# A change to a kernel

A Trainium2 kernel in Tile for eight cores. Each change is traced through the code before it is run; then its result is given, and at the end why.

## The reference

~~~python
import jax, jax.numpy as jnp
from jax import lax
import numpy as np
D_MODEL = 2048
BATCH = 1
SEQ = 256
DEPTH = 2
N_A_LAYERS = DEPTH // 2
N_B_LAYERS = DEPTH - N_A_LAYERS
POOL_WINDOWS = (2, 4, 8, 16)
N_POOL_GROUPS = len(POOL_WINDOWS)
POOL_GROUP_DIM = D_MODEL // N_POOL_GROUPS
HEAD_DIM = 128
N_HEADS = D_MODEL // HEAD_DIM
Q_BLOCK = 128
N_GROUPS = 4
EXPERTS_PER_GROUP = 4
N_EXPERTS = N_GROUPS * EXPERTS_PER_GROUP
TOP_K_IN_GROUP = 2
D_FF_EXPERT = D_MODEL // 4
EPS = 1e-6
kernel_name = "hybrid_pool_stickbreak_hmoe"
def rmsnorm(x, g):
    xf = x.astype(jnp.float32)
    y = xf * lax.rsqrt(jnp.mean(xf * xf, axis=-1, keepdims=True) + EPS)
    return (y * g.astype(jnp.float32)).astype(x.dtype)
def pool_mixer(x, pool_w, pool_scale):
    B, S, D = x.shape
    xf = x.reshape(B, S, N_POOL_GROUPS, POOL_GROUP_DIM).astype(jnp.float32)
    csum = jnp.cumsum(xf, axis=1)
    pos = jnp.arange(S)
    outs = []
    for gi, w in enumerate(POOL_WINDOWS):
        c = csum[:, :, gi]
        c_prev = jnp.pad(c, ((0, 0), (w, 0), (0, 0)))[:, :S]
        cnt = jnp.minimum(pos + 1, w).astype(jnp.float32)[None, :, None]
        outs.append((c - c_prev) / cnt - xf[:, :, gi])
    pooled = jnp.stack(outs, axis=2).astype(x.dtype)
    y = jnp.einsum("bsgc,gcd->bsgd", pooled, pool_w).reshape(B, S, D)
    return y * pool_scale
def head_rms(x, g):
    xf = x.astype(jnp.float32)
    y = xf * lax.rsqrt(jnp.mean(xf * xf, axis=-1, keepdims=True) + EPS)
    return (y * g.astype(jnp.float32)).astype(x.dtype)
def shared_kv(h, kv_norm, w_kv, k_norm):
    B, S, D = h.shape
    kv = rmsnorm(h, kv_norm) @ w_kv
    k, v = jnp.split(kv, 2, axis=-1)
    k = head_rms(k.reshape(B, S, N_HEADS, HEAD_DIM), k_norm)
    v = v.reshape(B, S, N_HEADS, HEAD_DIM)
    return k.transpose(0, 2, 1, 3), v.transpose(0, 2, 1, 3)
def stick_breaking(q, k, v):
    S = q.shape[2]
    scale = HEAD_DIM ** -0.5
    outs = []
    for b0 in range(0, S, Q_BLOCK):
        n_k = b0 + Q_BLOCK
        qb = q[:, :, b0:n_k]
        kb = k[:, :, :n_k]
        vb = v[:, :, :n_k]
        z = jnp.einsum("bhqd,bhkd->bhqk", qb, kb).astype(jnp.float32) * scale
        t_pos = b0 + jnp.arange(Q_BLOCK)
        s_pos = jnp.arange(n_k)
        causal = s_pos[None, :] < t_pos[:, None]
        log_keep = jnp.where(causal, jax.nn.log_sigmoid(-z), 0.0)
        after = lax.cumsum(log_keep, axis=3, reverse=True) - log_keep
        a = jnp.where(causal, jnp.exp(jax.nn.log_sigmoid(z) + after), 0.0)
        outs.append(jnp.einsum("bhqk,bhkd->bhqd", a.astype(vb.dtype), vb))
    return jnp.concatenate(outs, axis=2)
def stick_breaking_layer(x, k, v, w_q, q_norm, w_o):
    B, S, D = x.shape
    q = head_rms((x @ w_q).reshape(B, S, N_HEADS, HEAD_DIM), q_norm)
    o = stick_breaking(q.transpose(0, 2, 1, 3), k, v)
    return o.transpose(0, 2, 1, 3).reshape(B, S, D) @ w_o
def hier_moe(x, w_grp, b_grp, w_rt, b_rt, w_gate, w_up, w_down):
    B, S, D = x.shape
    T = B * S
    xt = x.reshape(T, D)
    grp_logits = (xt @ w_grp + b_grp).astype(jnp.float32)
    grp_prob = jax.nn.softmax(grp_logits, axis=-1)
    g_idx = jnp.argmax(grp_logits, axis=-1)
    g_w = jnp.take_along_axis(grp_prob, g_idx[:, None], axis=-1)
    exp_logits = (jnp.einsum("td,gde->tge", xt, w_rt) + b_rt).astype(jnp.float32)
    sel = jnp.take_along_axis(exp_logits, g_idx[:, None, None], axis=1)[:, 0]
    top_v, top_i = lax.top_k(sel, TOP_K_IN_GROUP)
    top_w = jax.nn.softmax(top_v, axis=-1) * g_w
    within = jnp.sum(jax.nn.one_hot(top_i, EXPERTS_PER_GROUP, dtype=jnp.float32)
                     * top_w[..., None], axis=1)
    gate = (jax.nn.one_hot(g_idx, N_GROUPS, dtype=jnp.float32)[:, :, None]
            * within[:, None, :]).reshape(T, N_EXPERTS).astype(x.dtype)
    h = jax.nn.silu(jnp.einsum("td,edf->tef", xt, w_gate)) * jnp.einsum("td,edf->tef", xt, w_up)
    y = jnp.einsum("tef,efd->td", h * gate[:, :, None], w_down)
    return y.reshape(B, S, D)
def setup_float32(seed: int = 0) -> dict:
    key = jax.random.key(0)
    ks = jax.random.split(key, 20)
    f32 = jnp.float32
    D, C, HD, F = D_MODEL, POOL_GROUP_DIM, HEAD_DIM, D_FF_EXPERT
    def nrm(k, shape, fan_in):
        return jax.random.normal(k, shape, f32) * fan_in ** -0.5
    def gain(k, shape):
        return 1.0 + 0.05 * jax.random.normal(k, shape, f32)
    return {
        "x": jax.random.normal(ks[0], (BATCH, SEQ, D), f32),
        "norm_mix": gain(ks[1], (DEPTH, D)),
        "norm_ffn": gain(ks[2], (DEPTH, D)),
        "pool_w": nrm(ks[3], (N_A_LAYERS, N_POOL_GROUPS, C, C), C),
        "pool_scale": gain(ks[4], (N_A_LAYERS, D)),
        "kv_norm": gain(ks[5], (D,)),
        "w_kv": nrm(ks[6], (D, 2 * D), D),
        "k_norm": gain(ks[7], (HD,)),
        "w_q": nrm(ks[8], (N_B_LAYERS, D, D), D),
        "q_norm": gain(ks[9], (N_B_LAYERS, HD)),
        "w_o": nrm(ks[10], (N_B_LAYERS, D, D), D),
        "moe_w_grp": nrm(ks[11], (DEPTH, D, N_GROUPS), D),
        "moe_b_grp": 0.01 * jax.random.normal(ks[12], (DEPTH, N_GROUPS), f32),
        "moe_w_rt": nrm(ks[13], (DEPTH, N_GROUPS, D, EXPERTS_PER_GROUP), D),
        "moe_b_rt": 0.01 * jax.random.normal(ks[14], (DEPTH, N_GROUPS, EXPERTS_PER_GROUP), f32),
        "moe_w_gate": nrm(ks[15], (DEPTH, N_EXPERTS, D, F), D),
        "moe_w_up": nrm(ks[16], (DEPTH, N_EXPERTS, D, F), D),
        "moe_w_down": nrm(ks[17], (DEPTH, N_EXPERTS, F, D), F),
    }
def reference_float32(x, norm_mix, norm_ffn, pool_w, pool_scale, kv_norm, w_kv, k_norm,
              w_q, q_norm, w_o, moe_w_grp, moe_b_grp, moe_w_rt, moe_b_rt,
              moe_w_gate, moe_w_up, moe_w_down):
    h = x
    k = v = None
    for i in range(DEPTH):
        if i < N_A_LAYERS:
            h = h + pool_mixer(rmsnorm(h, norm_mix[i]), pool_w[i], pool_scale[i])
        else:
            j = i - N_A_LAYERS
            if j == 0:
                k, v = shared_kv(h, kv_norm, w_kv, k_norm)
            h = h + stick_breaking_layer(rmsnorm(h, norm_mix[i]), k, v,
                                         w_q[j], q_norm[j], w_o[j])
        h = h + hier_moe(rmsnorm(h, norm_ffn[i]), moe_w_grp[i], moe_b_grp[i],
                         moe_w_rt[i], moe_b_rt[i], moe_w_gate[i], moe_w_up[i],
                         moe_w_down[i])
    return h
_drawn_inputs = setup_float32
def setup_float32(seed=0):
    import zlib
    import numpy as np
    out = dict(_drawn_inputs(seed))
    spreads = {}
    factors = {'k_norm': 3.891, 'q_norm': 3.918, 'moe_b_grp': 5.177, 'moe_b_rt': 4.401}
    for name, (base, spread) in spreads.items():
        noise = np.random.default_rng([zlib.crc32(name.encode()), seed]).standard_normal(out[name].shape)
        drawn = base * np.exp(spread * noise) if base else spread * noise
        out[name] = __import__('jax').numpy.asarray(drawn.astype(out[name].dtype))
    for name, factor in factors.items():
        out[name] = (out[name] * factor).astype(out[name].dtype)
    return out
def setup_inputs():
    return {k: jnp.asarray(v).astype(jnp.bfloat16) for k, v in setup_float32(0).items()}
def reference(**inputs):
    out = reference_float32(**{k: v.astype(jnp.float32) for k, v in inputs.items()})
    return jax.tree.map(lambda v: v.astype(jnp.bfloat16), out)
~~~

## The kernel

This version passes the check below. Parts that the changes do not touch are left out, as marked.

~~~python
import numpy as np
import concourse.bass as bass
from concourse import mybir
from concourse.libnrt import ArmIdentity
from concourse.replica_groups import get_dma_mask_from_physical
F32 = mybir.dt.float32
F16 = mybir.dt.float16
B16 = mybir.dt.bfloat16
ALU = mybir.AluOpType
ACT = mybir.ActivationFunctionType
AX = mybir.AxisListType
EPS = 1e-6
D = 2048
CAP = 64
GROUPS = [list(range(8))]
ALL = ("core_a", "core_b", "hbm")
SYNC = mybir.DependencyInfo(mybir.DependencyClass.Sync, mybir.DependencyReason.DATA)
NOSYNC = mybir.DependencyInfo(mybir.DependencyClass.NoSync, mybir.DependencyReason.DATA)
LNEXP = "natural_log_exp_and_others"
SILU = "silu_and_others"
def input_shard_spec():
    return {
        "pool_w": (None, ("core_a", "core_b"), None, "hbm"),
        "pool_scale": (None, ALL),
        "w_q": (None, None, ALL),
        "w_o": (None, None, ALL),
        "moe_w_grp": (None, ALL, None),
        "moe_w_rt": (None, None, ALL, None),
        "moe_w_gate": (None, ALL, None, None),
        "moe_w_up": (None, ALL, None, None),
        "moe_w_down": (None, ALL, None, None),
    }
# ... lines 33 to 50 left out
def kernel(tc, ins, outs):
# ... lines 52 to 59 left out
    ET = mybir.EngineType
# ... lines 61 to 66 left out
    ):
        def psum(dt=F32, n=512):
            return pp.tile([128, n], dt, name="bank", tag="bank")
        mm = nc.tensor.matmul
        turn = [0]
        def collective(**kw):
            turn[0] += 1
            return tc.collective(replica_groups=GROUPS, stream="s%d" % (turn[0] % 4), **kw)
        def warm(n):
            ps = psum()
            for _ in range(n):
                mm(ps[:, 0:512], lhsT=ones16[:], rhs=cf16[:, 0:512], start=True, stop=True)
        queue = []
        def wload(shape, src, gate=None):
            t = ring.tile(shape, B16, name="wt", tag="w")
            d = nc.sync.dma_start(out=t[:], in_=src)
            if len(queue) >= 3:
                tc.add_manual_dep(d.ins, queue[-3].ins.name, SYNC, reason="depth")
            if gate is not None:
                tc.add_manual_dep(d.ins, gate.ins.name, SYNC, reason="gate")
            queue.append(d)
            return t
        def moe_item(it):
            l, c, e, k = it
            if k == "d":
                return [128, 2048], ins["moe_w_down"][l, e, c * 128 : (c + 1) * 128, :]
            nm = "moe_w_gate" if k == "g" else "moe_w_up"
            return [128, 4, 512], ins[nm][l, e, c * 512 : (c + 1) * 512, :].rearrange("(k p) f -> p k f", p=128)
        def attn_item(it):
            base, hlf = it
            rows = slice(hlf * 1024, (hlf + 1) * 1024)
            src = {
                "q": lambda: ins["w_q"][0, rows, :],
                "k": lambda: ins["w_kv"][rows, bass.ds(pid * 256, 256)],
                "v": lambda: ins["w_kv"][rows, bass.ds(pid * 256 + 2048, 256)],
                "o": lambda: ins["w_o"][0, rows, :],
            }[base]()
            return [128, 8, 256], src.rearrange("(k p) c -> p k c", p=128)
        W = {}
        def load(items, gate=None):
            for i, it in enumerate(items):
                shape, src = moe_item(it) if len(it) == 4 else attn_item(it)
                W[it] = wload(shape, src, gate if i == 0 else None)
        def moe_items(l):
            gu = [(l, c, e, k) for c in range(4) for e in range(2) for k in ("g", "u")]
            return gu + [(l, kf, e, "d") for kf in range(4) for e in range(2)]
        attn_items = [(b, h) for b in ("k", "q", "v", "o") for h in range(2)]
        wq = moe_items(0) + attn_items + moe_items(1)
        wpos = [0]
        def feed(n, gate=None):
            load(wq[wpos[0] : wpos[0] + n], gate)
            wpos[0] += n
        sched = tc.manual_schedule(engines={ET.PE, ET.Activation, ET.DVE, ET.SP})
        sched.__enter__()
        xg = cp.tile([128, 2, 512], B16, name="xg")
# ... lines 122 to 124 left out
        cf16 = cp.tile([128, 512 + CAP], F16, name="cf16")
        nc.scalar.dma_start(out=cf16[:], in_=cf_d[:, :])
        band = cp.tile([128, 384], F16, name="band")
        nc.scalar.dma_start(out=band[:], in_=band_d[bass.ds(grp, 1), :, :].rearrange("o p f -> (o p) f"))
        pw = cp.tile([128, 4, 256], B16, name="pw")
        nc.sync.dma_start(out=pw[:], in_=ins["pool_w"][0, 0].rearrange("(k p) d -> p k d", p=128))
        rrow = wk.tile([10, 1024], B16, name="rrow", tag="pf")
        nc.scalar.dma_start(out=rrow[0:8, :], in_=ins["moe_w_rt"].rearrange("l g d n -> (l g) (d n)"))
        nc.scalar.dma_start(out=rrow[8:10, :], in_=ins["moe_w_grp"].rearrange("l d n -> l (d n)"))
        vr = cp.tile([72, 128], B16, name="vr")
# ... lines 135 to 140 left out
        nc.sync.dma_start(out=vr[71:72, :], in_=ins["q_norm"][:, :])
        tab0 = nc.scalar.preload_act_table_set(LNEXP)
        feed(1)
        id16 = cf16[:, 0:128]
        tri16 = cf16[:, 256:384]
        mask16 = cf16[:, 384:512]
        iota16 = cf16[:, 512:]
        onesf = cp.tile([128, 128], F32, name="onesf")
        nc.vector.memset(onesf[:], 1.0)
        negones = cp.tile([128, 128], F32, name="negones")
        nc.vector.memset(negones[:], -1.0)
        ones16 = cp.tile([128, 128], F16, name="ones16")
        nc.vector.memset(ones16[:], 1.0)
        onesb = cp.tile([128, 128], B16, name="onesb")
        nc.vector.memset(onesb[:], 1.0)
        epst = cp.tile([128, 1], F32, name="epst")
        nc.vector.memset(epst[:], EPS)
        omax = cp.tile([128, 2], F32, name="omax")
        ovf = cp.tile([1, 1], mybir.dt.int32, name="ovf")
        xo = cp.tile([128, 2, 256], B16, name="xo")
        nc.vector.tensor_copy(xo[:], xg[:, :, bass.ds(par * 256, 256)])
        ssp = wk.tile([128, 2], F32, name="ssp")
        for tt in range(2):
            jk = wk.tile([128, 256], B16, name="jk", bufs=2)
            gate = nc.scalar.activation(jk[:], xo[:, tt, :], ACT.Square, accum_out=ssp[:, tt : tt + 1])
        ssa = wk.tile([128, 8, 2], F32, name="ssa")
        with collective(shared_outs=[ssa[:]], sems=1) as cc:
            (r,) = cc.sems
            inc = cc.remote_dma_broadcast_einops(ssa[:], ssp[:], remote_sem=r, repeat="R p f -> S p R f")
            cc.wait_inc(r, inc, acquire=[ssa[:]])
        feed(4, gate)
        brow = cp.tile([1, 2, 20], B16, name="brow")
        nc.gpsimd.dma_start(out=brow[:, :, 0:4], in_=ins["moe_b_grp"].rearrange("(o l) n -> o l n", o=1))
        nc.gpsimd.dma_start(out=brow[:, :, 4:20], in_=ins["moe_b_rt"].rearrange("(o l) g e -> o l (g e)", o=1))
        grow = cp.tile([1, 2, 256], B16, name="grow")
        nc.gpsimd.dma_start(out=grow[:], in_=ins["norm_ffn"][:, bass.ds(pid * 256, 256)].rearrange("(o l) d -> o l d", o=1))
        idb = cp.tile([128, 128], B16, name="idb")
        nc.vector.tensor_copy(idb[:], id16)
        cf = cp.tile([128, 256], F32, name="cf")
        nc.vector.tensor_copy(cf[:], cf16[:, 0:256])
        identf = cf[:, 0:128]
        negtri = cf[:, 128:256]
        xtp = psum().rearrange("p (j t) -> p j t", j=2)
        for j in range(2):
            for tt in range(2):
                mm(xtp[:, j, tt * 128 : (tt + 1) * 128], lhsT=xo[:, tt, j * 128 : (j + 1) * 128], rhs=idb[:], start=True, stop=True)
        xT = wk.tile([128, 2, 256], F32, name="xT", tag="xT")
        nc.vector.tensor_copy(xT[:], xtp)
        vps = psum(B16, 128)
        nc.tensor.transpose(vps[:, 0:72], vr[:], idb[0:72, 0:72])
        vc = cp.tile([128, 72], F32, name="vc")
        nc.vector.tensor_copy(vc[:], vps[:, 0:72])
        gqk = cp.tile([128, 1], F32, name="gqk")
        nc.vector.scalar_tensor_tensor(out=gqk[:], in0=vc[:, 70:71], scalar=128.0 ** -0.5, in1=vc[:, 71:72], op0=ALU.mult, op1=ALU.mult)
        gob = cp.tile([128, 2, 2], F32, name="gob")
        wr = cp.tile([128, 2, 2, 20], F32, name="wr")
        rps = psum(B16, 1024)[:, 0:80].rearrange("p (j n r) -> p j n r", j=2, n=4)
        for j in range(2):
            for n in range(4):
# ... lines 200 to 206 left out
        ssx = wk.tile([128, 2], F32, name="ssx")
        nc.vector.tensor_reduce(out=ssx[:], in_=ssa[:].rearrange("p r c -> p c r"), axis=AX.X, op=ALU.add)
        lnx = cp.tile([128, 2], F32, name="lnx")
        nc.scalar.activation(lnx[:], ssx[:], ACT.Ln, bias=epst[:], scale=1.0 / D)
        rx = cp.tile([128, 2], F32, name="rx")
        nc.scalar.activation(rx[:], lnx[:], ACT.Exp, scale=-0.5)
        xn = wk.tile([128, 2, 512], F16, name="xn", tag="xn")
        nc.vector.tensor_scalar(out=xn[:, 0, :], in0=xg[:, 0, :], scalar1=rx[:, 0:1], scalar2=None, op0=ALU.mult)
        nc.scalar.activation(xn[:, 1, :], xg[:, 1, :], ACT.Copy, scale=rx[:, 1:2])
        pf = wk.tile([128, 4, 256], F16, name="pf", tag="pf")
# ... lines 217 to 219 left out
        for c in range(4):
            mm(plp[c][:, 128:256], lhsT=xn[:, 1, c * 128 : (c + 1) * 128], rhs=band[:, 256:384], start=False, stop=True)
            if c % 2 == 0:
                nc.vector.tensor_scalar(out=pf[:, c, :], in0=plp[c][:, 0:256], scalar1=vc[:, c : c + 1], scalar2=None, op0=ALU.mult)
            else:
                nc.scalar.activation(pf[:, c, :], plp[c][:, 0:256], ACT.Copy, scale=vc[:, c : c + 1])
        yp = [psum() for _ in range(2)]
        h0 = cp.tile([128, 2, 256], F32, name="h0")
        for j in range(2):
            for c in range(4):
                mm(yp[j][:, 0:256], lhsT=pw[:, c, j * 128 : (j + 1) * 128], rhs=pf[:, c, :], start=(c == 0), stop=(c == 3))
            nc.vector.scalar_tensor_tensor(out=h0[:, j, :], in0=yp[j][:, 0:256], scalar=vc[:, 4 + j : 5 + j], in1=xT[:, j, :], op0=ALU.mult, op1=ALU.add)
        bbf = cp.tile([128, 2, 20], F32, name="bbf")
        gob_row = cp.tile([128, 2, 256], B16, name="gob_row")
        bps = psum()
        mm(bps[:, 0:40], lhsT=onesb[0:1, :], rhs=brow[:].rearrange("o l n -> o (l n)"), start=True, stop=True)
        gps = psum()
        mm(gps[:, 0:512], lhsT=onesb[0:1, :], rhs=grow[:].rearrange("o l d -> o (l d)"), start=True, stop=True)
        nc.vector.tensor_copy(bbf[:], bps[:, 0:40].rearrange("p (l n) -> p l n", l=2))
        nc.scalar.copy(gob_row[:], gps[:, 0:512].rearrange("p (l d) -> p l d", l=2))
        def diag_bcast(col2, dst):
            dg = wk.tile([128, 256], F32, name="dg")
            for tt in range(2):
                nc.vector.tensor_scalar(out=dg[:, tt * 128 : (tt + 1) * 128], in0=identf, scalar1=col2[:, tt : tt + 1], scalar2=None, op0=ALU.mult)
            ps = psum()
            mm(ps[:, 0:256], lhsT=onesf[:], rhs=dg[:], start=True, stop=True)
            return lambda: nc.vector.tensor_copy(dst, ps[:, 0:256])
        def bc(ap2, n):
            return ap2.unsqueeze(2).to_broadcast([128, 2, n])
        def moe_send(l, hT, s_col, st, hook=None):
            lp = psum()
            tp = psum()
            def logits(j):
                for tt in range(2):
                    mm(lp[:, tt * 20 : tt * 20 + 20], lhsT=hT[:, j, tt * 128 : (tt + 1) * 128], rhs=wr[:, l, j, :], start=(j == 0 and tt == 0), stop=(j == 1), skip_group_check=True)
            def flip(j):
                for tt in range(2):
                    nc.tensor.transpose(tp[:, tt * 256 + j * 128 : tt * 256 + (j + 1) * 128], hT[:, j, tt * 128 : (tt + 1) * 128], identf)
            logits(0)
            flip(0)
            flip(1)
            logits(1)
            plg = wk.tile([128, 2, 21], F32, name="plg")
            for tt in range(2):
                jk = wk.tile([128, 256], B16, name="jk", bufs=2)
                nc.scalar.activation(jk[:], tp[:, tt * 256 : (tt + 1) * 256], ACT.Square, accum_out=plg[:, tt, 20:21])
            g1 = nc.vector.tensor_copy(plg[:, :, 0:20], lp[:, 0:40].rearrange("p (a b) -> p a b", a=2))
            pu_ = wk.tile([128, 512], F16, name="pu_")
            for tt in range(2):
                g2 = nc.vector.scalar_tensor_tensor(out=pu_[:, tt * 256 : (tt + 1) * 256], in0=tp[:, tt * 256 : (tt + 1) * 256], scalar=s_col[:, tt : tt + 1], in1=gob_row[:, l, :], op0=ALU.mult, op1=ALU.mult)
            evl = wk.tile([128, 8, 42], F32, name="evl")
            ev = big.tile([128, 8, 512], F16, name="ev", tag="A", bufs=2)
            with collective(shared_outs=[evl[:], ev[:]], sems=2) as cc:
                ra, rb = cc.sems
                ia = cc.remote_dma_broadcast_einops(evl[:], plg[:].rearrange("p a b -> p (a b)"), remote_sem=ra, repeat="R p f -> S p R f")
                ib = cc.remote_dma_broadcast_einops(ev[:], pu_[:], remote_sem=rb, repeat="R p f -> S p R f")
                cc.wait_inc(ra, ia, acquire=[evl[:]])
                cc.wait_inc(rb, ib, acquire=[ev[:]])
            st.update(evl=evl, ev=ev)
            if hook is not None:
                hook(g1, g2)
        def moe_route(l, s_ln, st):
            lg = wk.tile([128, 2, 21], F32, name="lg")
            nc.vector.tensor_reduce(out=lg[:].rearrange("p a b -> p (a b)"), in_=st["evl"][:].rearrange("p r c -> p c r"), axis=AX.X, op=ALU.add)
            lnh = wk.tile([128, 2], F32, name="lnh", bufs=2)
            nc.scalar.activation(lnh[:], lg[:, :, 20], ACT.Ln, bias=epst[:], scale=1.0 / D)
            rinv = wk.tile([128, 2], F32, name="rinv", bufs=2)
            nc.scalar.activation(rinv[:], lnh[:], ACT.Exp, scale=-0.5)
            dl = wk.tile([128, 2], F32, name="dl")
            nc.vector.tensor_tensor(out=dl[:], in0=lnh[:], in1=s_ln[:], op=ALU.subtract)
            rp = wk.tile([128, 2], F32, name="rp", bufs=2)
            nc.scalar.activation(rp[:], dl[:], ACT.Exp, scale=-0.5)
            lo = wk.tile([128, 2, 20], F32, name="lo")
            for tt in range(2):
                nc.vector.scalar_tensor_tensor(out=lo[:, tt, :], in0=lg[:, tt, 0:20], scalar=rinv[:, tt : tt + 1], in1=bbf[:, l, :], op0=ALU.mult, op1=ALU.add)
            mg = wk.tile([128, 2], F32, name="mg")
            nc.vector.tensor_reduce(out=mg[:], in_=lo[:, :, 0:4], axis=AX.X, op=ALU.max)
            gs = wk.tile([128, 2, 4], F32, name="gs")
            nc.vector.tensor_tensor(out=gs[:], in0=lo[:, :, 0:4], in1=bc(mg[:], 4), op=ALU.subtract)
            t1 = wk.tile([128, 2, 16], F32, name="t1")
            mx = wk.tile([128, 2, 8], F32, name="mx")
            for tt in range(2):
                nc.vector.scalar_tensor_tensor(
                    out=t1[:, tt, :].rearrange("p (g e) -> p g e", g=4), in0=gs[:, tt, :].unsqueeze(2).to_broadcast([128, 4, 4]), scalar=1e30,
                    in1=lo[:, tt, 4:20].rearrange("p (g e) -> p g e", g=4), op0=ALU.mult, op1=ALU.add)
            for tt in range(2):
                nc.vector.max(out=mx[:, tt, :], in_=t1[:, tt, :])
            mk = wk.tile([128, 2, 16], F16, name="mk")
            nc.vector.tensor_tensor(out=mk[:], in0=t1[:], in1=bc(mx[:, :, 1], 16), op=ALU.is_ge)
            qp = psum()
            mm(qp[:, 0:16], lhsT=tri16, rhs=mk[:, 0, :], start=True, stop=True)
            mm(qp[:, 16:32], lhsT=tri16, rhs=mk[:, 1, :], start=True, stop=False)
            mm(qp[:, 16:32], lhsT=ones16[:], rhs=mk[:, 0, :], start=False, stop=True)
            if l == 1:
                warm(3)
            rpm = wk.tile([128, 2, 2], F32, name="rpm")
            nc.vector.tensor_tensor(out=rpm[:], in0=mk[:, :, bass.ds(pid * 2, 2)], in1=bc(rp[:], 2), op=ALU.mult)
            dm = wk.tile([128, 2], F32, name="dm")
            nc.vector.tensor_tensor(out=dm[:], in0=mx[:, :, 1], in1=mx[:, :, 0], op=ALU.subtract)
            poso = wk.tile([128, 2, 2], F32, name="poso")
            nc.vector.tensor_copy(poso[:], qp[:, 0:32].rearrange("p (a b) -> p a b", a=2)[:, :, bass.ds(pid * 2, 2)])
            ge = wk.tile([128, 2, 4], F32, name="ge")
            nc.scalar.activation(ge[:], gs[:], ACT.Exp)
            e2 = wk.tile([128, 2], F32, name="e2")
            nc.scalar.activation(e2[:], dm[:], ACT.Exp)
            st.update(lnh=lnh, rinv=rinv, t1=t1, mx=mx, mk=mk, qp=qp, rpm=rpm, poso=poso, ge=ge, e2=e2)
        def moe_gather(st, rnd=0):
            if rnd:
                nc.vector.tensor_scalar(out=st["poso"][:], in0=st["poso"][:], scalar1=float(CAP), scalar2=None, op0=ALU.subtract)
            P = wk.tile([128, 2, 2 * CAP], F16, name="P")
            for tt in range(2):
                for e in range(2):
                    nc.vector.tensor_scalar(out=P[:, tt, e * CAP : (e + 1) * CAP], in0=iota16, scalar1=st["poso"][:, tt, e : e + 1], scalar2=st["rpm"][:, tt, e : e + 1], op0=ALU.is_equal, op1=ALU.mult)
            xe = wk.tile([128, 16, 128], F16, name="xe")
            ev = st["ev"]
            for k4 in range(4):
                gp = psum().rearrange("p (k s) -> p k s", k=4)
                for k in range(4):
                    kt = k4 * 4 + k
                    for tt in range(2):
                        c0 = tt * 256 + (kt % 2) * 128
                        mm(gp[:, k, :], lhsT=ev[:, kt // 2, c0 : c0 + 128], rhs=P[:, tt, :], start=(tt == 0), stop=(tt == 1))
                if k4 % 2 == 0:
                    nc.vector.tensor_copy(xe[:, k4 * 4 : k4 * 4 + 4, :], gp)
                else:
                    nc.scalar.copy(xe[:, k4 * 4 : k4 * 4 + 4, :], gp)
            st["xe"] = xe
            nc.scalar.preload_act_table_set(SILU)
        def moe_weights(l, st):
            mk, mx, t1, e2, qp = st["mk"], st["mx"], st["t1"], st["e2"], st["qp"]
            mm(qp[:, 32:48], lhsT=ones16[:], rhs=mk[:, 0, :], start=True, stop=False)
            mm(qp[:, 32:48], lhsT=ones16[:], rhs=mk[:, 1, :], start=False, stop=True)
            sg = wk.tile([128, 2], F32, name="sg")
            nc.vector.tensor_reduce(out=sg[:], in_=st["ge"][:], axis=AX.X, op=ALU.add)
            w1 = wk.tile([128, 2], F32, name="w1")
            nc.vector.scalar_tensor_tensor(out=w1[:], in0=e2[:], scalar=1.0, in1=sg[:], op0=ALU.add, op1=ALU.mult)
            nc.vector.reciprocal(w1[:], w1[:])
            w2 = wk.tile([128, 2], F32, name="w2")
            nc.vector.tensor_tensor(out=w2[:], in0=w1[:], in1=e2[:], op=ALU.mult)
            nc.vector.tensor_tensor(out=w1[:], in0=w1[:], in1=w2[:], op=ALU.subtract)
            oh1 = wk.tile([128, 2, 16], F32, name="oh1")
            nc.vector.tensor_tensor(out=oh1[:], in0=t1[:], in1=bc(mx[:, :, 0], 16), op=ALU.is_ge)
            nc.vector.tensor_tensor(out=oh1[:], in0=oh1[:], in1=bc(w1[:], 16), op=ALU.mult)
            g16 = wk.tile([128, 2, 16], F32, name="g16")
            nc.vector.tensor_tensor(out=g16[:], in0=mk[:], in1=bc(w2[:], 16), op=ALU.mult)
            gh = wk.tile([128, 2, 16], F16, name="gh")
            nc.vector.tensor_tensor(out=gh[:], in0=g16[:], in1=oh1[:], op=ALU.add)
            ph = wk.tile([128, 2, 16], F16, name="ph")
            nc.vector.tensor_copy(ph[:].rearrange("p a b -> p (a b)"), qp[:, 0:32])
            nc.vector.tensor_reduce(out=omax[:, l : l + 1], in_=qp[:, 32:48], axis=AX.X, op=ALU.max)
            st.update(gh=gh, ph=ph)
        def moe_spread(st, rnd=0):
            if rnd:
                nc.vector.tensor_scalar(out=st["ph"][:], in0=st["ph"][:], scalar1=float(CAP), scalar2=None, op0=ALU.subtract)
            Pa = wk.tile([128, 2, 16, CAP], F16, name="Pa")
            for tt in range(2):
                nc.vector.tensor_tensor(out=Pa[:, tt], in0=iota16.unsqueeze(1).to_broadcast([128, 16, CAP]), in1=st["ph"][:, tt, :].unsqueeze(2).to_broadcast([128, 16, CAP]), op=ALU.is_equal)
                nc.vector.tensor_tensor(out=Pa[:, tt], in0=Pa[:, tt], in1=st["gh"][:, tt, :].unsqueeze(2).to_broadcast([128, 16, CAP]), op=ALU.mult)
            st["Pa"] = Pa
        def moe_ffn(l, st, hook3=None, kf_major=False):
            xe, Pa = st["xe"], st["Pa"]
            G, U = psum(), psum()
            def gu(kt, lo_, hi_):
                for bank, key in ((G, "g"), (U, "u")):
                    for e in range(2):
                        es = slice(e * CAP, (e + 1) * CAP)
                        mm(bank[es, lo_:hi_], lhsT=xe[:, kt, es], rhs=W[l, kt // 4, e, key][:, kt % 4, lo_:hi_], start=(kt == 0), stop=(kt == 15), skip_group_check=True)
            for kt in range(12):
                gu(kt, 0, 512)
            for hf in range(2):
                for kt in range(12, 16):
                    gu(kt, hf * 256, hf * 256 + 256)
            hh = wk.tile([128, 512], F16, name="hh")
            hhT = wk.tile([128, 4, 128], F16, name="hhT")
            PT = big.tile([128, 8, 256], F16, name="PT")
            def act(hf):
                fs = slice(hf * 256, (hf + 1) * 256)
                sg1 = wk.tile([128, 256], F32, name="sg1", bufs=2)
                nc.scalar.activation(sg1[:], G[:, fs], ACT.Silu)
                nc.vector.tensor_tensor(out=hh[:, fs], in0=sg1[:], in1=U[:, fs], op=ALU.mult)
            def flip(hf):
                htp = psum(F16, 256)
                for f in range(2):
                    nc.tensor.transpose(htp[:, f * 128 : (f + 1) * 128], hh[:, hf * 256 + f * 128 : hf * 256 + (f + 1) * 128], id16)
                nc.vector.tensor_copy(hhT[:, 2 * hf : 2 * hf + 2, :], htp[:].rearrange("p (f s) -> p f s", f=2))
            yds = []
            ye = wk.tile([128, 2, 8, 128], F16, name="ye")
            yr = big.tile([128, 2, 8, 128], F16, name="yr")
            def down(q, kf):
                if kf == 0:
                    yds.append(psum())
                j, S0 = q // 2, (q % 2) * 4
                for e in range(2):
                    es = slice(e * CAP, (e + 1) * CAP)
                    w = W[l, kf, e, "d"][:].rearrange("p (S j i) -> p j S i", S=8, j=2)[:, j, S0 : S0 + 4, :]
                    mm(yds[q][es, :], lhsT=hhT[:, kf, es], rhs=w, start=(kf == 0), stop=(kf == 3))
            def emit(q):
                j, S0 = q // 2, (q % 2) * 4
                dst = ye[:, j, S0 : S0 + 4, :]
                src = yds[q][:].rearrange("p (S i) -> p S i", S=4)
                return nc.vector.tensor_copy(dst, src) if q % 2 == 0 else nc.scalar.copy(dst, src)
            def spread_flip():
                ptps = []
                for R2 in range(2):
                    ptp = psum(F16, 1024).rearrange("p (r t) -> p r t", r=4)
                    for rr in range(4):
                        for tt in range(2):
                            R = R2 * 4 + rr
                            nc.tensor.transpose(ptp[:, rr, tt * 128 : (tt + 1) * 128], Pa[:, tt, 2 * R : 2 * R + 2, :].rearrange("p e s -> p (e s)"), id16)
                    ptps.append(ptp)
                return ptps
# ... lines 431 to 458 left out
            with collective(shared_outs=[yr[:]], sems=2) as cc:
# ... lines 460 to 462 left out
                for j in range(2):
                    cc.wait_inc(cc.sems[j], incs[j], acquire=[yr[:, j]])
            st.update(yr=yr, PT=PT, last=last)
        def combine(st, j, src, dst):
            sp = psum()
            for R in range(8):
                mm(sp[:, 0:256], lhsT=st["yr"][:, j, R, :], rhs=st["PT"][:, R, :], start=(R == 0), stop=(R == 7))
            nc.vector.tensor_tensor(out=dst[:, j, :], in0=sp[:, 0:256], in1=src[:, j, :], op=ALU.add)
        def rounds(l, st, src, dst):
            for rnd in range(256 // CAP):
                load(moe_items(l))
                moe_gather(st, rnd)
                moe_spread(st, rnd)
                moe_ffn(l, st)
                for j in range(2):
                    combine(st, j, src if rnd == 0 else dst, dst)
        ws = {}
        def scale(base, hlf, eng, ks=range(8)):
            t = W[base, hlf]
            gcol = {"k": 38, "q": 54, "v": 38}[base]
# ... lines 483 to 492 left out
        def attn_send(st, hsrc, add, sb0, hook=None):
            h1 = cp.tile([128, 2, 256], F32, name="h1", tag="h1")
            hp = wk.tile([128, 2, 256], F16, name="hp")
            sq = wk.tile([128, 2, 256], F32, name="sq", tag="xT")
# ... lines 497 to 507 left out
            ssm = wk.tile([128, 2], F32, name="ssm")
            nc.vector.tensor_copy(ssm[:], s1p[:, 0:2])
            eh = big.tile([128, 2, 8, 256], F16, name="eh", tag="A", bufs=2)
            ssr = wk.tile([128, 8, 2], F32, name="ssr")
            with collective(shared_outs=[eh[:], ssr[:]], sems=3) as cc:
                incs = [cc.remote_dma_broadcast_einops(eh[:, j], hp[:, j, :], remote_sem=cc.sems[j], repeat="R p f -> S p R f") for j in range(2)]
                incs.append(cc.remote_dma_broadcast_einops(ssr[:], ssm[:], remote_sem=cc.sems[2], repeat="R p f -> S p R f"))
                for j in range(2):
                    cc.wait_inc(cc.sems[j], incs[j], acquire=[eh[:, j]])
                cc.wait_inc(cc.sems[2], incs[2], acquire=[ssr[:]])
            if hook is not None:
                hook(g)
            return h1, eh, ssr
        def attn(eh, ssr, L0, hook=None):
            ss1 = wk.tile([128, 2], F32, name="ss1")
            nc.vector.tensor_reduce(out=ss1[:], in_=ssr[:].rearrange("p r c -> p c r"), axis=AX.X, op=ALU.add)
            L1 = cp.tile([128, 2], F32, name="L1", tag="L1")
            nc.scalar.activation(L1[:], ss1[:], ACT.Ln, bias=epst[:], scale=1.0 / D)
            r1 = cp.tile([128, 2], F32, name="r1", tag="r1")
            dL = wk.tile([128, 2], F32, name="dL")
            nc.vector.tensor_tensor(out=dL[:], in0=L1[:], in1=L0[:], op=ALU.subtract)
            ep = wk.tile([128, 2], F32, name="ep")
            nc.scalar.activation(ep[:], dL[:], ACT.Exp)
            nc.vector.tensor_scalar(out=ep[:], in0=ep[:], scalar1=EPS, scalar2=None, op0=ALU.mult)
            rq = wk.tile([128, 2], F32, name="rq")
            nc.scalar.activation(rq[:], dL[:], ACT.Exp, scale=-0.5)
            nc.scalar.activation(r1[:], L1[:], ACT.Exp, scale=-0.5)
            epb = wk.tile([128, 256], F32, name="epb")
            kT = wk.tile([128, 2, 256], F16, name="kT")
            qT = wk.tile([128, 2, 256], F16, name="qT")
            vt = wk.tile([128, 2, 256], F16, name="vt")
            pb = {}
            def proj(base, h, j):
                if j == 0:
                    pb[base, h] = psum()
                for R in range(8):
                    kt = 2 * R + j
                    mm(pb[base, h][:, 0:256], lhsT=ws[base, kt // 8][:, kt % 8, h * 128 : (h + 1) * 128], rhs=eh[:, j, R, :], start=(j == 0 and R == 0), stop=(j == 1 and R == 7))
            rrs = {}
            def hn1(base, h):
                ps = pb[base, h]
                s2 = wk.tile([128, 256], B16, name="s2", bufs=2)
                nc.scalar.activation(s2[:], ps[:, 0:256], ACT.Square)
                p2 = psum()
                mm(p2[:, 0:256], lhsT=onesb[:], rhs=s2[:], start=True, stop=True)
                rr = wk.tile([128, 256], F32, name="rr", bufs=2)
                nc.vector.scalar_tensor_tensor(out=rr[:], in0=p2[:, 0:256], scalar=1.0 / 128, in1=epb[:], op0=ALU.mult, op1=ALU.add)
                rrs[base, h] = rr
            def hn2(base, h):
                ps, rr = pb[base, h], rrs[base, h]
                nc.scalar.activation(rr[:], rr[:], ACT.Ln)
                nc.scalar.activation(rr[:], rr[:], ACT.Exp, scale=-0.5)
                if base == "k":
                    nc.vector.scalar_tensor_tensor(out=kT[:, h, :], in0=ps[:, 0:256], scalar=gqk[:], in1=rr[:], op0=ALU.mult, op1=ALU.mult)
                else:
                    nc.vector.tensor_tensor(out=qT[:, h, :], in0=ps[:, 0:256], in1=rr[:], op=ALU.mult)
            vb = {}
            def vproj(tt, j):
                if j == 0:
                    vb[tt] = psum()
                for R in range(8):
                    kt = 2 * R + j
                    mm(vb[tt][:, 0:256], lhsT=eh[:, j, R, tt * 128 : (tt + 1) * 128], rhs=ws["v", kt // 8][:, kt % 8, :], start=(kt == 0), stop=(kt == 15))
            def vout(tt):
                nc.scalar.activation(vt[:, tt, :], vb[tt][:, 0:256], ACT.Copy, scale=rq[:, tt : tt + 1])
            op = wk.tile([128, 2, 256], F16, name="op")
            def scores(h):
# ... lines 575 to 579 left out
                a = wk.tile([128, 384], F32, name="za", bufs=2)
# ... lines 581 to 583 left out
                s = wk.tile([128, 384], F32, name="zs", bufs=2)
                nc.vector.scalar_tensor_tensor(out=s[:], in0=z[:, 0:384], scalar=0.0, in1=a[:], op0=ALU.max, op1=ALU.add)
                return z, s
            def cumul(z, s):
                mm(z[:, 0:256], lhsT=negtri, rhs=s[:, 0:256], start=False, stop=False, skip_group_check=True)
                mm(z[:, 128:256], lhsT=negones[:], rhs=s[:, 256:384], start=False, stop=False, skip_group_check=True)
                mm(z[:, 256:384], lhsT=negtri, rhs=s[:, 256:384], start=False, stop=True, skip_group_check=True)
                at = wk.tile([128, 384], F16, name="at", bufs=2)
                nc.scalar.activation(at[:], z[:, 0:384], ACT.Exp)
                return at
            def mix(h, at):
                o = psum()
                mm(o[:, 0:256], lhsT=vt[:, 0, h * 128 : (h + 1) * 128], rhs=at[:, 0:256], start=True, stop=False)
                mm(o[:, 128:256], lhsT=vt[:, 1, h * 128 : (h + 1) * 128], rhs=at[:, 256:384], start=False, stop=True)
                return nc.vector.tensor_copy(op[:, h, :], o[:, 0:256])
# ... lines 599 to 626 left out
            eo = big.tile([128, 2, 8, 256], F16, name="eo", tag="A", bufs=2)
            with collective(shared_outs=[eo[:]], sems=2) as cc:
                incs = [cc.remote_dma_broadcast_einops(eo[:, h], op[:, h, :], remote_sem=cc.sems[h], repeat="R p f -> S p R f") for h in range(2)]
                for h in range(2):
                    cc.wait_inc(cc.sems[h], incs[h], acquire=[eo[:, h]])
            if hook is not None:
                hook(g)
            return eo, L1, r1
        def oproj(eo, h1):
            h2 = cp.tile([128, 2, 256], F32, name="h2", tag="h2")
            hp2 = [psum() for _ in range(2)]
            for h in range(2):
                for j in range(2):
                    for R in range(8):
                        kt = 2 * R + h
                        mm(hp2[j][:, 0:256], lhsT=W["o", kt // 8][:, kt % 8, j * 128 : (j + 1) * 128], rhs=eo[:, h, R, :], start=(h == 0 and R == 0), stop=(h == 1 and R == 7))
                    if h == 1:
                        nc.vector.tensor_tensor(out=h2[:, j, :], in0=hp2[j][:, 0:256], in1=h1[:, j, :], op=ALU.add)
            return h2
        ov = out[0].rearrange("(tt p) (r d) -> p tt r d", p=128, d=256)
        def send_out(of):
            eof = big.tile([128, 2, 8, 256], B16, name="eof", tag="A", bufs=2)
            with collective(shared_outs=[eof[:]], sems=2) as cc:
                incs = []
                for tt in range(2):
                    incs.append(cc.remote_dma_broadcast_einops(eof[:, tt], of[:, tt, :], remote_sem=cc.sems[tt], repeat="R p f -> S p R f"))
                for tt in range(2):
                    cc.wait_inc(cc.sems[tt], incs[tt], acquire=[eof[:, tt]])
                    (nc.sync if tt == 0 else nc.scalar).dma_start(out=ov[:, tt], in_=eof[:, tt])
        def send_root(of, eof):
            cores = {a.logical: a for a in (ArmIdentity(k, n=128) for k in range(128))}
            for tt in range(2):
                nc.sync.dma_start(out=ov[:, tt, 0, :], in_=of[:, tt, :])
            with collective(shared_outs=[eof[:]], sems=2) as cc:
                for arm in tc.SwitchCoreId([ET.Pool], n=128):
                    me = arm.logical % 8
                    root = cores[arm.logical - me].pa
                    if me:
                        mask = get_dma_mask_from_physical(arm.pa.phys, root.phys)
                        for tt in range(2):
                            cc.remote_dma(eof[:, tt, me - 1, :], of[:, tt, :], remote_sem=cc.sems[tt], pid=root.pnc, routing_id=root.rid, dma_engine_mask=mask)
                    else:
                        cc.wait_entry_barrier(synchronizes=[])
                        peers = [cores[arm.logical + r].pa for r in range(1, 8)]
                        n = sum(bin(get_dma_mask_from_physical(p.phys, root.phys)).count("1") for p in peers)
                        for tt in range(2):
                            cc.wait_inc(cc.sems[tt], n, acquire=[eof[:, tt]])
            for tt in range(2):
                (nc.sync if tt == 0 else nc.scalar).dma_start(out=ov[:, tt, 1:8, :], in_=eof[:, tt])
        st = {}
        moe_send(0, h0, rx, st, hook=lambda g1, g2: feed(18, None))
        moe_route(0, lnx, st)
        moe_gather(st)
        sb0 = wk.tile([128, 256], F32, name="sb0")
        diag_bcast(st["rinv"], sb0[:])()
        moe_weights(0, st)
        moe_spread(st)
        feed(3)
        def h3_(g):
            feed(1, g)
            scale("k", 0, "v")
            scale("k", 1, "a")
        moe_ffn(0, st, hook3=h3_)
        def h4_(g):
            feed(3 + 9, g)
            scale("q", 0, "v")
            scale("q", 1, "v")
            scale("v", 0, "v")
            scale("v", 1, "p")
            warm(4)
        h1, eh, ssr = attn_send(st, h0, True, sb0, hook=h4_)
        def h5_(g):
            feed(4, g)
            warm(6)
        eo, L1, r1 = attn(eh, ssr, st["lnh"], hook=h5_)
        h2 = oproj(eo, h1)
        fps = []
        def residual():
            for tt in range(2):
                fp = psum()
                for j in range(2):
                    mm(fp[:, j * 128 : (j + 1) * 128], lhsT=h2[:, j, tt * 128 : (tt + 1) * 128], rhs=identf, start=(j == 0), stop=False, skip_group_check=True)
                fps.append(fp)
        moe_send(1, h2, r1, st, hook=lambda g1, g2: (feed(12, g2), residual(), warm(12)))
# ... lines 711 to 714 left out
        eor = big.tile([128, 2, 7, 256], B16, name="eor", tag="A", bufs=2)
        nc.vector.memset(eor[:], 0.0)
        moe_ffn(1, st, kf_major=True)
        warm(6)
        of = wk.tile([128, 2, 256], B16, name="of")
# ... lines 720 to 729 left out
        om = wk.tile([1, 1], F32, name="om")
# ... lines 731 to 735 left out
        with tc.If(most > CAP):
# ... lines 737 to 741 left out
            sbf = wk.tile([128, 256], F32, name="sb0")
            diag_bcast(st["rinv"], sbf[:])()
            acc = wk.tile([128, 2, 256], F32, name="acc", tag="xn")
# ... lines 745 to 756 left out
            of = wk.tile([128, 2, 256], B16, name="of")
# ... lines 758 to 764 left out
~~~

## The check

Each version is built for the chip and then run in the instruction-level simulator with its race detector on. The run must end, and the outputs must be finite and agree with the reference within bounds. A version can fail by a data race, a semaphore race, a deadlock, NaN or inf, wrong values, a read of memory that it has not written, or a refusal by the build. The simulator fills memory that was never written with NaN and refuses most reads of bytes that still belong to an earlier tile. Tile gives a tile its slot at its first write; tiles of one tag take their slots in the order in which the code first writes them, while other ready work may be reordered; a deadlock over slots is found when the kernel is built. The race detector takes semaphore waits and drains, with what follows from them, as order. Queue order serves between TensorE's matmuls and transposes, except in the row-tile case below; on another engine it does not order a compute instruction's write after an earlier compute instruction's read, whatever the distance. It also counts as data races, when nothing orders them, two engines on one PSUM bank and 32-partition quadrant, reads included; two matmuls from different row tiles of one tiling mode into one bank and quadrant; and two Pool instructions in which different Q7 cores both read or both write the same 16 partitions, the cores being counted from each operand's start partition. A wait on an engine's compute instruction covers its earlier compute instructions. Most reads of SBUF or PSUM bytes last written under another tensor's name are refused, padding included.

## Change 1, to the kernel above

~~~diff
--- before.py
+++ after.py
@@ -155,6 +155,8 @@
         nc.vector.memset(onesb[:], 1.0)
         epst = cp.tile([128, 1], F32, name="epst")
         nc.vector.memset(epst[:], EPS)
+        iotam = cp.tile([128, CAP], F16, name="iotam")
+        nc.vector.tensor_scalar(out=iotam[:], in0=iota16, scalar1=1000.0, scalar2=None, op0=ALU.subtract)
         omax = cp.tile([128, 2], F32, name="omax")
         ovf = cp.tile([1, 1], mybir.dt.int32, name="ovf")
         xo = cp.tile([128, 2, 256], B16, name="xo")
@@ -168,7 +170,7 @@
             (r,) = cc.sems
             inc = cc.remote_dma_broadcast_einops(ssa[:], ssp[:], remote_sem=r, repeat="R p f -> S p R f")
             cc.wait_inc(r, inc, acquire=[ssa[:]])
-        feed(4, gate)
+        feed(7, gate)
         brow = cp.tile([1, 2, 20], B16, name="brow")
         nc.gpsimd.dma_start(out=brow[:, :, 0:4], in_=ins["moe_b_grp"].rearrange("(o l) n -> o l n", o=1))
         nc.gpsimd.dma_start(out=brow[:, :, 4:20], in_=ins["moe_b_rt"].rearrange("(o l) g e -> o l (g e)", o=1))
@@ -246,7 +248,7 @@
             return lambda: nc.vector.tensor_copy(dst, ps[:, 0:256])
         def bc(ap2, n):
             return ap2.unsqueeze(2).to_broadcast([128, 2, n])
-        def moe_send(l, hT, s_col, st, hook=None):
+        def moe_send(l, hT, s_col, st, hook=None, dispatch=False):
             lp = psum()
             tp = psum()
             def logits(j):
@@ -268,13 +270,20 @@
             for tt in range(2):
                 g2 = nc.vector.scalar_tensor_tensor(out=pu_[:, tt * 256 : (tt + 1) * 256], in0=tp[:, tt * 256 : (tt + 1) * 256], scalar=s_col[:, tt : tt + 1], in1=gob_row[:, l, :], op0=ALU.mult, op1=ALU.mult)
             evl = wk.tile([128, 8, 42], F32, name="evl")
-            ev = big.tile([128, 8, 512], F16, name="ev", tag="A", bufs=2)
-            with collective(shared_outs=[evl[:], ev[:]], sems=2) as cc:
-                ra, rb = cc.sems
-                ia = cc.remote_dma_broadcast_einops(evl[:], plg[:].rearrange("p a b -> p (a b)"), remote_sem=ra, repeat="R p f -> S p R f")
-                ib = cc.remote_dma_broadcast_einops(ev[:], pu_[:], remote_sem=rb, repeat="R p f -> S p R f")
-                cc.wait_inc(ra, ia, acquire=[evl[:]])
-                cc.wait_inc(rb, ib, acquire=[ev[:]])
+            if dispatch:
+                ev = None
+                with collective(shared_outs=[evl[:]], sems=1) as cc:
+                    ia = cc.remote_dma_broadcast_einops(evl[:], plg[:].rearrange("p a b -> p (a b)"), remote_sem=cc.sems[0], repeat="R p f -> S p R f")
+                    cc.wait_inc(cc.sems[0], ia, acquire=[evl[:]])
+            else:
+                ev = big.tile([128, 8, 512], F16, name="ev", tag="A", bufs=2)
+                with collective(shared_outs=[evl[:], ev[:]], sems=2) as cc:
+                    ra, rb = cc.sems
+                    ia = cc.remote_dma_broadcast_einops(evl[:], plg[:].rearrange("p a b -> p (a b)"), remote_sem=ra, repeat="R p f -> S p R f")
+                    ib = cc.remote_dma_broadcast_einops(ev[:], pu_[:], remote_sem=rb, repeat="R p f -> S p R f")
+                    cc.wait_inc(ra, ia, acquire=[evl[:]])
+                    cc.wait_inc(rb, ib, acquire=[ev[:]])
+            st.update(pu=pu_)
             st.update(evl=evl, ev=ev)
             if hook is not None:
                 hook(g1, g2)
@@ -322,7 +331,7 @@
             nc.scalar.activation(ge[:], gs[:], ACT.Exp)
             e2 = wk.tile([128, 2], F32, name="e2")
             nc.scalar.activation(e2[:], dm[:], ACT.Exp)
-            st.update(lnh=lnh, rinv=rinv, t1=t1, mx=mx, mk=mk, qp=qp, rpm=rpm, poso=poso, ge=ge, e2=e2)
+            st.update(rp=rp, lnh=lnh, rinv=rinv, t1=t1, mx=mx, mk=mk, qp=qp, rpm=rpm, poso=poso, ge=ge, e2=e2)
         def moe_gather(st, rnd=0):
             if rnd:
                 nc.vector.tensor_scalar(out=st["poso"][:], in0=st["poso"][:], scalar1=float(CAP), scalar2=None, op0=ALU.subtract)
@@ -344,6 +353,37 @@
                 else:
                     nc.scalar.copy(xe[:, k4 * 4 : k4 * 4 + 4, :], gp)
             st["xe"] = xe
+            nc.scalar.preload_act_table_set(SILU)
+        def moe_dispatch(st, hook=None):
+            mk, qp, pu_ = st["mk"], st["qp"], st["pu"]
+            ph = wk.tile([128, 2, 16], F16, name="ph")
+            nc.vector.scalar_tensor_tensor(out=ph[:], in0=mk[:], scalar=-1000.0, in1=qp[:, 0:32].rearrange("p (a b) -> p a b", a=2), op0=ALU.mult, op1=ALU.add)
+            Pa = wk.tile([128, 2, 16, CAP], F16, name="Pa")
+            up = wk.tile([128, 512], F16, name="up", tag="hh")
+            gps = [[psum() for _ in range(2)] for _ in range(2)]
+            xs = wk.tile([128, 8, 2, 128], F16, name="xs", tag="ye")
+            for tt in range(2):
+                nc.scalar.activation(up[:, tt * 256 : (tt + 1) * 256], pu_[:, tt * 256 : (tt + 1) * 256], ACT.Copy, scale=st["rp"][:, tt : tt + 1])
+                nc.vector.tensor_tensor(out=Pa[:, tt], in0=iotam[:].unsqueeze(1).to_broadcast([128, 16, CAP]), in1=ph[:, tt, :].unsqueeze(2).to_broadcast([128, 16, CAP]), op=ALU.is_equal)
+            for tt in range(2):
+                for half in range(2):
+                    for j in range(2):
+                        mm(gps[half][j][:, 0:512], lhsT=up[:, tt * 256 + j * 128 : tt * 256 + (j + 1) * 128], rhs=Pa[:, tt, half * 8 : (half + 1) * 8, :].rearrange("p e s -> p (e s)"), start=(tt == 0), stop=(tt == 1))
+            for half in range(2):
+                for j in range(2):
+                    dst = xs[:, half * 4 : half * 4 + 4, j, :]
+                    src = gps[half][j][:, 0:512].rearrange("p (S i) -> p S i", S=4)
+                    if j == 0:
+                        g = nc.vector.tensor_copy(dst, src)
+                    else:
+                        nc.scalar.copy(dst, src)
+            xe = wk.tile([128, 16, 128], F16, name="xe")
+            with collective(shared_outs=[xe[:]], sems=1) as cc:
+                inc = cc.remote_dma_broadcast_einops(xe[:].rearrange("p (R j) s -> p R (j s)", j=2), xs[:].rearrange("p S j s -> p S (j s)"), remote_sem=cc.sems[0], rearrange="R p S f -> S p R f")
+                cc.wait_inc(cc.sems[0], inc, acquire=[xe[:]])
+            if hook is not None:
+                hook(g)
+            st.update(xe=xe, Pa=Pa)
             nc.scalar.preload_act_table_set(SILU)
         def moe_weights(l, st):
             mk, mx, t1, e2, qp = st["mk"], st["mx"], st["t1"], st["e2"], st["qp"]
@@ -364,16 +404,20 @@
             nc.vector.tensor_tensor(out=g16[:], in0=mk[:], in1=bc(w2[:], 16), op=ALU.mult)
             gh = wk.tile([128, 2, 16], F16, name="gh")
             nc.vector.tensor_tensor(out=gh[:], in0=g16[:], in1=oh1[:], op=ALU.add)
-            ph = wk.tile([128, 2, 16], F16, name="ph")
-            nc.vector.tensor_copy(ph[:].rearrange("p a b -> p (a b)"), qp[:, 0:32])
             nc.vector.tensor_reduce(out=omax[:, l : l + 1], in_=qp[:, 32:48], axis=AX.X, op=ALU.max)
-            st.update(gh=gh, ph=ph)
+            if "Pa" not in st:
+                ph = wk.tile([128, 2, 16], F16, name="ph")
+                nc.vector.tensor_copy(ph[:].rearrange("p a b -> p (a b)"), qp[:, 0:32])
+                st.update(ph=ph)
+            st.update(gh=gh)
         def moe_spread(st, rnd=0):
             if rnd:
                 nc.vector.tensor_scalar(out=st["ph"][:], in0=st["ph"][:], scalar1=float(CAP), scalar2=None, op0=ALU.subtract)
-            Pa = wk.tile([128, 2, 16, CAP], F16, name="Pa")
-            for tt in range(2):
-                nc.vector.tensor_tensor(out=Pa[:, tt], in0=iota16.unsqueeze(1).to_broadcast([128, 16, CAP]), in1=st["ph"][:, tt, :].unsqueeze(2).to_broadcast([128, 16, CAP]), op=ALU.is_equal)
+            new = "ph" in st
+            Pa = wk.tile([128, 2, 16, CAP], F16, name="Pa") if new else st["Pa"]
+            for tt in range(2):
+                if new:
+                    nc.vector.tensor_tensor(out=Pa[:, tt], in0=iota16.unsqueeze(1).to_broadcast([128, 16, CAP]), in1=st["ph"][:, tt, :].unsqueeze(2).to_broadcast([128, 16, CAP]), op=ALU.is_equal)
                 nc.vector.tensor_tensor(out=Pa[:, tt], in0=Pa[:, tt], in1=st["gh"][:, tt, :].unsqueeze(2).to_broadcast([128, 16, CAP]), op=ALU.mult)
             st["Pa"] = Pa
         def moe_ffn(l, st, hook3=None, kf_major=False):
@@ -389,7 +433,7 @@
             for hf in range(2):
                 for kt in range(12, 16):
                     gu(kt, hf * 256, hf * 256 + 256)
-            hh = wk.tile([128, 512], F16, name="hh")
+            hh = wk.tile([128, 512], F16, name="hh", tag="hh")
             hhT = wk.tile([128, 4, 128], F16, name="hhT")
             PT = big.tile([128, 8, 256], F16, name="PT")
             def act(hf):
@@ -403,7 +447,7 @@
                     nc.tensor.transpose(htp[:, f * 128 : (f + 1) * 128], hh[:, hf * 256 + f * 128 : hf * 256 + (f + 1) * 128], id16)
                 nc.vector.tensor_copy(hhT[:, 2 * hf : 2 * hf + 2, :], htp[:].rearrange("p (f s) -> p f s", f=2))
             yds = []
-            ye = wk.tile([128, 2, 8, 128], F16, name="ye")
+            ye = wk.tile([128, 2, 8, 128], F16, name="ye", tag="ye")
             yr = big.tile([128, 2, 8, 128], F16, name="yr")
             def down(q, kf):
                 if kf == 0:
@@ -674,9 +718,9 @@
             for tt in range(2):
                 (nc.sync if tt == 0 else nc.scalar).dma_start(out=ov[:, tt, 1:8, :], in_=eof[:, tt])
         st = {}
-        moe_send(0, h0, rx, st, hook=lambda g1, g2: feed(18, None))
+        moe_send(0, h0, rx, st, hook=lambda g1, g2: feed(6, g1), dispatch=True)
         moe_route(0, lnx, st)
-        moe_gather(st)
+        moe_dispatch(st, hook=lambda g: feed(9, g))
         sb0 = wk.tile([128, 256], F32, name="sb0")
         diag_bcast(st["rinv"], sb0[:])()
         moe_weights(0, st)
~~~

### Trace

1. The hunks in order.
 - A new constant `iotam` [128, 64] F16 is written by VectorE from `iota16`.
 - `feed(4, gate)` becomes `feed(7, gate)`.
 - `moe_send` gains `dispatch`. If true, only `evl` is broadcast (one semaphore) and `ev` is None. `st` gains `pu`.
 - `moe_route` also stores `rp`.
 - New `moe_dispatch`: tiles `ph`, `Pa`, `up` (tag "hh"), `xs` (tag "ye"), `xe`, four PSUM banks, one collective on `xe`. It stores `xe` and `Pa`.
 - `moe_weights` makes `ph` only `if "Pa" not in st`.
 - `moe_spread` makes a new `Pa` only if `"ph" in st`, else reuses `st["Pa"]`.
 - `hh` and `ye` get explicit tags.
 - The layer 0 calls use `dispatch=True`, `moe_dispatch`, and feeds of 6 and 9.

2. `iotam` reads `iota16 = cf16[:, 512:]`, 64 columns, loaded by DMA and named earlier in the code; Tile adds the wait on that load. Values are iota minus 1000, at most 1000 in magnitude, and integers that small are exact in F16. Both operands lie in SBUF, so the instruction is legal.

3. Do the feeds still line up with the items? Before: 1 + 1 + 4 + 18 + 3 = 27 items, then 1 in `h3_`, 12 in `h4_`. After: 1 + 1 + 7 + 6 + 9 + 3 = 27. The total before `moe_ffn(0)` agrees, so each later feed takes the same items. The gates are `gate` (ScalarE Square), `g1` (the `plg` copy) and `g` (the last VectorE copy into `xs`). None of these depends on a weight in the ring, so no cycle arises from a gate.

4. `moe_send(0, ..., dispatch=True)`: `pu_` is still computed and kept as `st["pu"]`; `evl` has its own semaphore with the matching `ia`. The `ev` broadcast goes away together with its wait on `rb`. The remaining reader of `st["ev"]` is `moe_gather`, which layer 0 no longer calls on the printed main path. Layer 1 takes the else branch, which stores a real `ev`.

5. `moe_dispatch` values. `ph = mk * -1000 + pos`. For a chosen pair at position 5 this is -995, and `iotam` at index 5 from a zero base is -995, so they match. For an unchosen pair `ph` is between 0 and 256, while `iotam` stays near -1000 to -937: no match. A chosen position beyond the capacity matches nothing, as before. The input `qp` is the only PSUM tensor input and `mk` is in SBUF, which is legal for VectorE. `up = pu_ * rp` replaces the `rp` factor formerly carried by `rpm` in `P`.

6. Banks and groups. Four `gps` tiles, each 512 F32 columns, fill one bank each; `qp` is live in another, since `moe_weights` later writes `qp[:, 32:48]`. For each `(half, j)` the first matmul has tt = 0 and `start=True`, the second tt = 1 and `stop=True`, and no other group shares that bank. The PSUM page of the Trainium skill says a `first_mm` clears the bits of its whole bank, so separate banks are what matters here, and they are separate.

7. Layout of the exchange. For half = 0, columns are experts 0 to 7 times 64, split as S = 4 blocks of 128, so block S holds experts 2S and 2S+1. For half = 1 the blocks are S = 4 to 7. `xs[:, S, j, :]` is sent to core S and lands in `xe` at `2R + j`. `moe_ffn` reads `xe[:, kt, es]` with kt = 2R + j, i.e. features 256R + 128j, and e splits the 128 columns at 64. First trip kt = 0 is core 0, j = 0; middle kt = 7 is core 3, j = 1; last kt = 15 is core 7, j = 1. All agree.

8. Tags "hh" and "ye". `up` is last read by the dispatch matmuls, before `hh` is first written in `moe_ffn`. `xs` is last read by the broadcast, before `ye` is written. First writes follow code order, and neither later tile is needed to release the earlier one, so no slot cycle appears. The receive into `xe` is declared through `shared_outs` and acquired by `cc.wait_inc(cc.sems[0], inc, acquire=[xe[:]])` before `moe_ffn` reads it.

9. `moe_weights(0, st)` and `moe_spread(st)` in layer 0. "Pa" is in `st`, so no `ph` is stored there; the `ph` of `moe_dispatch` is a local and is not stored either. `moe_spread` finds `new` False, takes `st["Pa"]` and multiplies it in place by `gh`. The matmuls that read the 0/1 `Pa` come earlier, and Tile orders the write after them. Layer 0 gets the intended combine matrix.

10. Layer 1: which `st` does it use? `st = {}` is printed once on the main path, before `moe_send(0, ...)`. The layer 1 call is `moe_send(1, h2, r1, st, hook=...)`, with every line from `h2 = oproj(eo, h1)` up to it printed and no new dict among them. Its updates store `pu`, `evl` and `ev`, and do not remove "Pa". Lines 711 to 714, and parts of `moe_ffn` and `attn_send`, are left out; the printed lines show no removal of the key, and the diff adds none.

11. Following that: in layer 1 `moe_weights(1, st)` meets `if "Pa" not in st` as False, so no `ph` is built from the new `qp`. Then `moe_spread(st)` has `"ph" in st` False, so `Pa = st["Pa"]` is layer 0's tile, already holding onehot0 * gh0. It is multiplied by layer 1's `gh`, giving onehot0 * gh0 * gh1.

12. What does `moe_ffn(1, ...)` then do? `xe` comes from `moe_gather` with layer 1 positions in `P`, so expert rows are arranged by layer 1 routing. `PT` is the transpose of the stale `Pa`. A token whose layer 1 experts differ from layer 0's gets weight zero; where they coincide the slot is the layer 0 position, generally another token's row, and the weight is a product of two gates. All bytes were written and are finite, and the tile is still referenced, so no NaN or refused read follows. Layer 1's whole expert term is wrong for almost every token, a large share of the increment to the output.

13. The overflow branch `tc.If(most > CAP)` is mostly left out. If it reuses this same dict, `moe_spread(st, 1)` would look up `st["ph"]` and fail with a missing key while the kernel is being traced; whether line 737 to 741 make a fresh dict is not shown, so that stays only a possibility.

14. Weighing. Exchange, banks, semaphores, tags and feeds close. The stale "Pa" key in layer 1 follows from printed lines on every schedule and gives finite, wrong output. A missing-key stop of the build in the overflow branch is possible, but rests on unseen lines. The forecast is wrong values from layer 1's combine matrix.

Verdict before the run: it gives wrong values (chance of passing: 7 in 100).

### Result

The version gave wrong values.

~~~text
AssertionError: relative error 1.465190e-01 > 2e-2
assert 0.14651896221591557 < 0.02
~~~

## Trying a fix

Step 11 found it: `"Pa"` outlives layer 0, so layer 1 combines with a stale matrix, giving 0.1465 against 2e-2. The repair must make that key describe one routing. Dropping it in `moe_send` covers every later call on a shared dictionary, while layer 0's dispatch still sets it.

~~~diff
--- before.py
+++ after.py
@@ -284,4 +284,5 @@
                     cc.wait_inc(ra, ia, acquire=[evl[:]])
                     cc.wait_inc(rb, ib, acquire=[ev[:]])
+            st.pop("Pa", None)
             st.update(pu=pu_)
             st.update(evl=evl, ev=ev)
~~~

In layer 1 `moe_weights` now finds no `"Pa"`, builds `ph` from the new `qp`, and `moe_spread` makes a fresh tile. Layer 0's flips are over by then, and its combine needs only `PT` and `yr`. The new `ph` and `Pa` reuse existing tags, so no space is added. A second value fault in the layer 0 exchange could still be hidden, or a left-out line may want the old key; both look unlikely. Chance of passing: 88 in 100.

The patched version passed the check.

The pass confirms that dropping `"Pa"` in `moe_send` closes the fault; the patched version was not run on a chip. The patch cures: layer 1 builds its own `ph` and `Pa`, while layer 0's dispatch is kept whole. It gives up nothing of the change. The key could also be removed just before `moe_send(1, h2, r1, st, ...)`; that form was not run. How the branch under `tc.If(most > CAP)` uses its dictionary is left out, so the gain there is not shown.

## Why change 1 failed

The deciding rule comes from the code: whether a key is present picks the path, and the one dictionary made by `st = {}` serves both layers. Before change 1, `moe_weights` and `moe_spread` made `ph` and `Pa` anew on each call, so an old entry could not be picked up. A chip would compute the same wrong combine (not run), since the wrong instructions are what is built.

The trace in hindsight. Steps 9 to 12 decided it: the key set in layer 0, its test in layer 1, the reused tile. Recounted: 1 + 1 + 7 + 6 + 9 + 3 = 27 equals 1 + 1 + 4 + 18 + 3; 5 - 1000 = -995; kt = 7 is core 3, j = 1; kt = 15 is core 7, j = 1. The pass of the patched version, which keeps the dispatch, fits steps 4 to 8. Step 12's "almost every token" was an estimate. Steps 10 to 13 leaned on left-out lines: layer 1's calls of `moe_gather`, `moe_weights` and `moe_spread` are not printed. The pass bears out steps 10 and 11, since removing the one key is enough. For step 13, the first result shows that no missing key stopped the build.

To carry over. When a change makes a helper choose its path by whether a key stands in a dictionary, trace the second use of that dictionary and find the line that removes or replaces the key.
